# A change to a kernel

A Trainium2 kernel in Tile. Each change is traced through the code before it is run; then its result is given, and at the end why.

## The reference

~~~python
import math
import jax, jax.numpy as jnp
from jax import lax
import numpy as np
D_MODEL = 1024
BATCH = 1
SEQ = 256
DEPTH = 2
N_META = 16
N_MIXERS = 2
POOL_WINDOWS = (2, 4, 8, 16)
N_POOL_GROUPS = len(POOL_WINDOWS)
POOL_GROUP = D_MODEL // N_POOL_GROUPS
DIFF_HEAD_DIM = 64
DIFF_HEADS = D_MODEL // (2 * DIFF_HEAD_DIM)
D_FF = 256 * ((8 * D_MODEL // 3 + 255) // 256)
Q_BLOCK = 128
EPS = 1e-6
N_POOL_LAYERS = (DEPTH + 1) // 2
N_ATTN_LAYERS = DEPTH // 2
kernel_name = 'hybrid_pool_diffattn_macaron'
def rmsnorm(x, g):
    xf = x.astype(jnp.float32)
    y = xf * lax.rsqrt(jnp.mean(xf * xf, axis=-1, keepdims=True) + EPS)
    return (y * g.astype(jnp.float32)).astype(x.dtype)
def swiglu(h, w1, w3, w2):
    return (jax.nn.silu(h @ w1) * (h @ w3)) @ w2
def lambda_init_fn(layer_idx):
    return 0.8 - 0.6 * math.exp(-0.3 * layer_idx)
def causal_multiscale_pool(h, w, b, scale):
    bsz, L, D = h.shape
    hf = h.astype(jnp.float32)
    cs = jnp.pad(jnp.cumsum(hf, axis=1), ((0, 0), (1, 0), (0, 0)))
    hg = hf.reshape(bsz, L, N_POOL_GROUPS, POOL_GROUP)
    csg = cs.reshape(bsz, L + 1, N_POOL_GROUPS, POOL_GROUP)
    t = jnp.arange(L)
    pooled = []
    for g, win in enumerate(POOL_WINDOWS):
        lo = jnp.maximum(t + 1 - win, 0)
        cnt = (t + 1 - lo).astype(jnp.float32)
        pooled.append((csg[:, 1:, g] - csg[:, lo, g]) / cnt[None, :, None])
    pooled = jnp.stack(pooled, axis=2)
    diff = (pooled - hg).astype(h.dtype)
    y = jnp.einsum('blgc,gcd->blgd', diff, w) + b
    return y.reshape(bsz, L, D) * scale
def diff_attention(h, w_qkv, w_o, lq1, lk1, lq2, lk2, subln_g, lambda_init):
    bsz, L, D = h.shape
    H, d = DIFF_HEADS, DIFF_HEAD_DIM
    q, k, v = jnp.split(h @ w_qkv, 3, axis=-1)
    q = q.reshape(bsz, L, H, 2, d)
    k = k.reshape(bsz, L, H, 2, d)
    v = v.reshape(bsz, L, H, 2 * d)
    lam = (jnp.exp(jnp.sum(lq1.astype(jnp.float32) * lk1.astype(jnp.float32)))
           - jnp.exp(jnp.sum(lq2.astype(jnp.float32) * lk2.astype(jnp.float32)))
           + lambda_init)
    n_blk = -(-L // Q_BLOCK)
    Lp = n_blk * Q_BLOCK
    qb = jnp.pad(q, ((0, 0), (0, Lp - L), (0, 0), (0, 0), (0, 0)))
    qb = qb.reshape(bsz, n_blk, Q_BLOCK, H, 2, d).transpose(1, 0, 2, 3, 4, 5)
    key_pos = jnp.arange(L)
    neg = jnp.finfo(jnp.float32).min
    def block(args):
        qi, i = args
        s = jnp.einsum('bqhcd,bkhcd->bhcqk', qi, k).astype(jnp.float32) * (d ** -0.5)
        qpos = i * Q_BLOCK + jnp.arange(Q_BLOCK)
        mask = key_pos[None, :] <= qpos[:, None]
        p = jax.nn.softmax(jnp.where(mask, s, neg), axis=-1)
        a = p[:, :, 0] - lam * p[:, :, 1]
        return jnp.einsum('bhqk,bkhe->bqhe', a.astype(v.dtype), v)
    o = lax.map(block, (qb, jnp.arange(n_blk)))
    o = o.transpose(1, 0, 2, 3, 4).reshape(bsz, Lp, H, 2 * d)[:, :L]
    o = rmsnorm(o, subln_g) * (1.0 - lambda_init)
    return o.reshape(bsz, L, H * 2 * d) @ w_o
def setup_inputs(seed: int = 0) -> dict:
    key = jax.random.key(seed)
    ks = jax.random.split(key, 20)
    f32 = jnp.float32
    nrm = lambda k, s, sc: jax.random.normal(k, s, f32) * sc
    gain = lambda k, s: 1.0 + 0.02 * jax.random.normal(k, s, f32)
    NP, NA = N_POOL_LAYERS, N_ATTN_LAYERS
    return {
        'x': jax.random.normal(ks[0], (BATCH, SEQ, D_MODEL), f32),
        'meta_tokens': nrm(ks[1], (N_META, D_MODEL), 1.0),
        'ffn_norm_pre': gain(ks[2], (DEPTH, 2, D_MODEL)),
        'ffn_norm_post': gain(ks[3], (DEPTH, 2, D_MODEL)),
        'ffn_w1': nrm(ks[4], (DEPTH, 2, D_MODEL, D_FF), D_MODEL ** -0.5),
        'ffn_w3': nrm(ks[5], (DEPTH, 2, D_MODEL, D_FF), D_MODEL ** -0.5),
        'ffn_w2': nrm(ks[6], (DEPTH, 2, D_FF, D_MODEL), D_FF ** -0.5),
        'mix_norm_pre': gain(ks[7], (DEPTH, D_MODEL)),
        'mix_norm_post': gain(ks[8], (DEPTH, D_MODEL)),
        'pool_w': nrm(ks[9], (NP, N_POOL_GROUPS, POOL_GROUP, POOL_GROUP), POOL_GROUP ** -0.5),
        'pool_b': nrm(ks[10], (NP, N_POOL_GROUPS, POOL_GROUP), 0.01),
        'pool_scale': 1.0 + 0.1 * jax.random.normal(ks[11], (NP, D_MODEL), f32),
        'attn_w_qkv': nrm(ks[12], (NA, D_MODEL, 3 * D_MODEL), D_MODEL ** -0.5),
        'attn_w_o': nrm(ks[13], (NA, D_MODEL, D_MODEL), D_MODEL ** -0.5),
        'attn_lambda_q1': nrm(ks[14], (NA, DIFF_HEAD_DIM), 0.1),
        'attn_lambda_k1': nrm(ks[15], (NA, DIFF_HEAD_DIM), 0.1),
        'attn_lambda_q2': nrm(ks[16], (NA, DIFF_HEAD_DIM), 0.1),
        'attn_lambda_k2': nrm(ks[17], (NA, DIFF_HEAD_DIM), 0.1),
        'attn_subln': gain(ks[18], (NA, 2 * DIFF_HEAD_DIM)),
    }
def reference(x, meta_tokens, ffn_norm_pre, ffn_norm_post, ffn_w1, ffn_w3, ffn_w2,
              mix_norm_pre, mix_norm_post, pool_w, pool_b, pool_scale,
              attn_w_qkv, attn_w_o, attn_lambda_q1, attn_lambda_k1, attn_lambda_q2,
              attn_lambda_k2, attn_subln):
    bsz = x.shape[0]
    meta = jnp.broadcast_to(meta_tokens[None].astype(x.dtype), (bsz, N_META, x.shape[-1]))
    h = jnp.concatenate([meta, x], axis=1)
    for i in range(DEPTH):
        f = swiglu(rmsnorm(h, ffn_norm_pre[i, 0]), ffn_w1[i, 0], ffn_w3[i, 0], ffn_w2[i, 0])
        h = h + 0.5 * rmsnorm(f, ffn_norm_post[i, 0])
        hn = rmsnorm(h, mix_norm_pre[i])
        j = i // N_MIXERS
        if i % N_MIXERS == 0:
            m = causal_multiscale_pool(hn, pool_w[j], pool_b[j], pool_scale[j])
        else:
            m = diff_attention(hn, attn_w_qkv[j], attn_w_o[j], attn_lambda_q1[j],
                               attn_lambda_k1[j], attn_lambda_q2[j], attn_lambda_k2[j],
                               attn_subln[j], lambda_init_fn(i))
        h = h + rmsnorm(m, mix_norm_post[i])
        f = swiglu(rmsnorm(h, ffn_norm_pre[i, 1]), ffn_w1[i, 1], ffn_w3[i, 1], ffn_w2[i, 1])
        h = h + 0.5 * rmsnorm(f, ffn_norm_post[i, 1])
    return h[:, N_META:]
_drawn_inputs = setup_inputs
def setup_inputs(seed=0):
    import zlib
    import numpy as np
    out = dict(_drawn_inputs(seed))
    spreads = {}
    factors = {'ffn_norm_post': 3.119,
     'attn_lambda_q1': 200.0,
     'attn_subln': 200.0,
     'mix_norm_pre': 3.01,
     'mix_norm_post': 3.499}
    for name, (base, spread) in spreads.items():
        noise = np.random.default_rng([zlib.crc32(name.encode()), seed]).standard_normal(out[name].shape)
        drawn = base * np.exp(spread * noise) if base else spread * noise
        out[name] = __import__('jax').numpy.asarray(drawn.astype(out[name].dtype))
    for name, factor in factors.items():
        out[name] = (out[name] * factor).astype(out[name].dtype)
    return out
~~~

## The kernel

This version passes the check below. Parts that the changes do not touch are left out, as marked.

~~~python
import math
from contextlib import ExitStack
import concourse.bass as bass
import concourse.tile as tile
from concourse import mybir
from concourse._compat import with_exitstack
from concourse.masks import make_identity
F32 = mybir.dt.float32
F32R = mybir.dt.float32r
AF = mybir.ActivationFunctionType
ALU = mybir.AluOpType
ENG = mybir.EngineType
PSUM = bass.MemoryType.PSUM
P = 128
D = 1024
NK = D // P
NMETA = 16
SEQ = 256
L = NMETA + SEQ
FF = 2816
NB = FF // P
H = 8
HD = 64
EPS = 1e-6
WINDOWS = (2, 4, 8, 16)
NEG = -3.0e38
LAMBDA_INIT = 0.8 - 0.6 * math.exp(-0.3)
UNIT = 1024
W2_CUT = (8, 7, 7)
RAW_BUFS = 6
WT_BUFS = 8
SLACK = 1
EARLY = 3
AHEAD = 1
WARM = 3
ROT = 0
REFILL_POOL = (6, 7)
REFILL = [[0, 0, 0, 0, 1, 1, 2, 2]] * 5
C_FPRE, C_FPOST, C_MPRE, C_MPOST, C_PB, C_PS, C_SUB = 0, 32, 64, 80, 96, 104, 112
C_ALL = 113
class Weights:
    def __init__(self, nc, raw_pool, pool, units):
        self.nc, self.raw_pool, self.pool, self.units = nc, raw_pool, pool, units
        self.raws, self.parts = {}, {}
        self.loaded = self.highs = self.done = self.used = 0
    def _load(self):
        u = self.loaded
        src, n = self.units[u][:2]
        self.raws[u] = self.raw_pool.tile([P, UNIT], F32, tag="raw", name="raw")
        self.nc.sync.dma_start(out=self.raws[u][:, :n], in_=src)
        self.loaded += 1
    def load_ahead(self, upto=10 ** 9):
        while self.loaded < min(len(self.units), self.done + RAW_BUFS, upto):
            self._load()
    def _high(self):
        u = self.highs
        if u == len(self.units):
            return
        self.load_ahead()
        n = self.units[u][1]
        self.highs += 1
        if len(self.units[u]) > 2:
            self.nc.scalar.copy(out=self.units[u][2], in_=self.raws[u][:, :n])
            return
        hi = self.pool.tile([P, UNIT], F32R, tag="whi", name="whi", bufs=WT_BUFS + 1)
        self.nc.scalar.copy(out=hi[:, :n], in_=self.raws[u][:, :n])
        self.parts[u] = [hi, None]
    def split(self, count=1):
        for _ in range(count):
# ... lines 70 to 78 left out
            lo = self.pool.tile([P, UNIT], F32R, tag="wlo", name="wlo")
# ... lines 80 to 83 left out
    def take(self):
        while len(self.units[self.used]) > 2:
            self.used += 1
        u = self.used
        while self.done <= u:
            self.split()
        self.used += 1
        return self.parts.pop(u)
    def refill(self, limit=1, held=0):
        self.split(max(0, min(limit, self.used - held + WT_BUFS - SLACK - self.done)))
@with_exitstack
def trunk(ctx, tc, ht, w13a, w13b, w2t, w2n, wqkva, wqkv, wo, wp, vec, lamv, mask, band, fix, gpost, out):
    nc = tc.nc
    ctx.enter_context(tc.manual_schedule(engines={ENG.PE, ENG.Activation, ENG.DVE, ENG.SP}))
    const = ctx.enter_context(tc.tile_pool(name="const", bufs=1))
    act = ctx.enter_context(tc.tile_pool(name="act", bufs=1))
    raw_pool = ctx.enter_context(tc.tile_pool(name="raw", bufs=RAW_BUFS))
    wt = ctx.enter_context(tc.tile_pool(name="wt", bufs=WT_BUFS))
    tmp = ctx.enter_context(tc.tile_pool(name="tmp", bufs=2))
    units = []
    early = ExitStack()
    bands = early.enter_context(tc.tile_pool(name="bands", bufs=1, side="right")).tile([P, 4, 672], F32R, name="bands")
    def up_units(i, b):
        return [(w13b[i, b - 3, c], 1024) for c in range(2)]
    def ffn_units(i):
        units.extend((w13a[i, k], 768) for k in range(NK))
        for b in range(3, NB):
            units.extend(up_units(i, b))
            if i == 0 and b % 4 == 0 and b < 20:
                units.append((band[:, b // 4 - 1], 672, bands[:, b // 4 - 1]))
        for j in range(NK):
            at = 0
            for m in W2_CUT:
                units.append((w2t[i, j, :, at * P:(at + m) * P], m * P))
                at += m
# ... lines 119 to 131 left out
    h = [act.tile([P, L], F32, name=f"h{j}", tag=f"h{j}") for j in range(NK)]
    vt = const.tile([P, C_ALL], F32, name="vt")
# ... lines 134 to 137 left out
    ones = const.tile([P, P], F32, name="ones")
    nc.gpsimd.memset(ones, -0.5 / D)
    ones_e = const.tile([P, P], F32, name="ones_e")
    nc.gpsimd.memset(ones_e, -0.5 / P)
    eps_c = const.tile([P, 1], F32, name="eps_c")
    nc.gpsimd.memset(eps_c, EPS)
    zero_c = const.tile([P, 1], F32, name="zero_c")
    nc.gpsimd.memset(zero_c, 0.0)
    ident = const.tile([P, P], F32, name="ident")
    make_identity(nc, ident)
    dummy = const.tile([P, 1], F32, name="dummy")
    nc.scalar.activation(out=dummy, in_=eps_c, func=AF.Abs_reciprocal_sqrt)
    half = const.tile([P, 32], F32, name="half")
    pbs = const.tile([P, NK], F32, name="pbs")
    psg = const.tile([P, NK], F32, name="psg")
    subg = const.tile([P, 1], F32, name="subg")
    pbg = const.tile([P, NK], F32, name="pbg")
    fix_t = const.tile([P, 4, NMETA], F32, name="fix_t")
    nc.gpsimd.dma_start(out=fix_t, in_=fix)
    def mm3(out_ap, a, b, start, stop):
        nc.tensor.matmul(out_ap, lhsT=a[0], rhs=b[0], start=start, stop=False)
        nc.tensor.matmul(out_ap, lhsT=a[1], rhs=b[0], start=False, stop=False)
        nc.tensor.matmul(out_ap, lhsT=a[0], rhs=b[1], start=False, stop=stop)
    def wcol(parts, c, n=P):
        return parts[0][:, c:c + n], parts[1][:, c:c + n]
    def xcol(x, lo, hi):
        return x[0][:, lo:hi], x[1][:, lo:hi]
    def warm(bank, operand, count, n=256):
        idle = bank()
        for _ in range(count):
            nc.tensor.matmul(idle[:, :n], lhsT=operand[:, 0:P], rhs=operand[:, 0:n], start=True, stop=True)
    def newton(out, y, s, n, off):
        t = tmp.tile([P, L], F32, tag="nt", name="nt", bufs=1)[:, :n]
        nc.vector.tensor_tensor(t, y, y, ALU.mult)
        nc.vector.scalar_tensor_tensor(t, s, off, t, ALU.add, ALU.mult)
        nc.vector.scalar_tensor_tensor(out, t, 1.5, y, ALU.add, ALU.mult)
    def rsqrt_table(s, n, eps, tag, width=L):
        y = tmp.tile([P, width], F32, tag=f"ny{tag}", name="ny", bufs=1)[:, :n]
        nc.scalar.activation(out=y, in_=s, func=AF.Abs_reciprocal_sqrt, scale=-2.0, bias=eps_c if eps else zero_c)
        return y
    def rsqrt(s, n, eps, tag, width=L, ahead=None):
        y = rsqrt_table(s, n, eps, tag, width)
        if ahead is not None:
            table(ahead, y[:, 0:1])
        newton(y, y, s, n, -0.5 * EPS if eps else 0.0)
        return y
    def table(func, src):
        nc.scalar.activation(out=dummy, in_=src, func=func)
    class Residual:
        def __init__(self, post, gcol):
            self.post, self.g = post, gcol
            self.n = post.n if post else L
            self.sq = [None] * NK
            self.x = [None] * NK
            self.hi = [None] * NK
        def begin(self):
            n = self.n
            for j, (a, b) in enumerate(self.post.ab):
                t = tmp.tile([P, L], F32, tag="rt", name="rt")
                nc.vector.tensor_tensor(t[:, :n], b[:, :n], self.post.y, ALU.mult)
                self.hi[j] = act.tile([P, L], F32R, tag=f"xhi{j}", name="xhi")
                nc.vector.tensor_tensor(self.hi[j][:, :n], a[:, :n], t[:, :n], ALU.add)
            self.post.refine()
            self.product(0)
        def product(self, j):
            n = self.n
            t = tmp.tile([P, L], F32, tag="rt", name="rt")
            nc.vector.tensor_tensor(t[:, :n], self.post.bt[j][:, :n], self.post.r[:, :n], ALU.mult)
            self.t = t
        def tile(self, j):
            n, g = self.n, vt[:, self.g + j:self.g + j + 1]
            hj = h[j][:, :n]
            nc.vector.tensor_tensor(hj, hj, self.t[:, :n], ALU.add)
            hi = self.hi[j]
            if hi is None:
                hi = act.tile([P, L], F32R, tag=f"xhi{j}", name="xhi")
                nc.scalar.mul(out=hi[:, :n], in_=hj, mul=g)
            sq = tmp.tile([P, L], F32, tag="rsq", name="rsq", bufs=3)
            nc.scalar.activation(out=sq[:, :n], in_=hj, func=AF.Square)
            self.sq[j] = sq
            if j < NK - 1:
                self.product(j + 1)
            if j:
                self.square(j - 1)
            lo = act.tile([P, L], F32R, tag=f"xlo{j}", name="xlo")
            nc.vector.scalar_tensor_tensor(lo[:, :n], hj, g, hi[:, :n].bitcast(F32), ALU.mult, ALU.subtract)
            if j == NK - 1:
                self.square(j)
            self.x[j] = (hi, lo)
        def square(self, j):
            n = self.n
            if j == 0:
                return
            acc = tmp.tile([P, L], F32, tag="acc", name="acc")
            prev = self.sq[0] if j == 1 else self.acc
            nc.vector.tensor_tensor(acc[:, :n], prev[:, :n], self.sq[j][:, :n], ALU.add)
            self.acc = acc
    class Start(Residual):
        def begin(self):
            pass
        def tile(self, j):
            hi = act.tile([P, L], F32R, tag=f"xhi{j}", name="xhi")
            lo = act.tile([P, L], F32R, tag=f"xlo{j}", name="xlo")
            g = vt[:, self.g + j:self.g + j + 1]
            nc.scalar.mul(out=hi, in_=h[j], mul=g)
            nc.vector.scalar_tensor_tensor(lo, h[j], g, hi.bitcast(F32), ALU.mult, ALU.subtract)
            sq = tmp.tile([P, L], F32, tag="rsq", name="rsq", bufs=3)
            nc.scalar.activation(out=sq, in_=h[j], func=AF.Square)
            self.sq[j] = sq
            self.x[j] = (hi, lo)
            self.square(j)
    class Post:
        def __init__(self, n, gains, next_gain, ahead=AHEAD):
            self.n, self.gains, self.next, self.ahead, self.acc = n, gains, next_gain, ahead, None
            self.ab = []
            self.bt = [None] * NK
            self.sq = [None] * NK
        def first(self, j):
            if j >= self.ahead:
                return
            n, g = self.n, vt[:, self.next + j:self.next + j + 1]
            a = act.tile([P, L], F32, tag=f"xlo{j}", name="a")
            b = act.tile([P, L], F32, tag=f"xhi{j}", name="b")
            nc.scalar.mul(out=a[:, :n], in_=h[j][:, :n], mul=g)
            nc.scalar.mul(out=b[:, :n], in_=self.bt[j][:, :n], mul=g)
            self.ab.append((a, b))
        def scaled(self, j, y, bias=None):
            self.bt[j] = act.tile([P, L], F32, tag=f"bt{j}", name="bt")
            o, g = self.bt[j][:, :self.n], self.gains[:, j:j + 1]
            if bias is None:
                nc.scalar.mul(out=o, in_=y, mul=g)
            else:
                nc.scalar.activation(out=o, in_=y, func=AF.Identity, scale=g, bias=bias)
        def squared(self, j, y, scale=1.0, bias=0.0, add=True):
            n = self.n
            sq = tmp.tile([P, L], F32, tag="sq", name="sq", bufs=3)
            nc.scalar.activation(out=sq[:, :n], in_=y, func=AF.Square, scale=scale, bias=bias)
            self.sq[j] = sq
            if add and j < NK - 1:
                self.add(j)
        def add(self, j):
            n, sq = self.n, self.sq[j]
            if self.acc is None:
                self.acc = sq
            else:
                acc = tmp.tile([P, L], F32, tag="pacc", name="pacc")
                nc.vector.tensor_tensor(acc[:, :n], self.acc[:, :n], sq[:, :n], ALU.add)
                self.acc = acc
        def rms(self, bank, eps):
            n = self.n
            s = bank()
            nc.tensor.matmul(s[:, :n], lhsT=ones, rhs=self.acc[:, :n], start=True, stop=False)
            nc.tensor.matmul(s[:, :n], lhsT=ones, rhs=self.sq[NK - 1][:, :n], start=False, stop=True)
            self.s, self.off = s[:, :n], -0.5 * EPS if eps else 0.0
            self.y = rsqrt_table(self.s, n, eps, "r1")
        def refine(self):
            self.r = tmp.tile([P, L], F32, tag="r1", name="r1", bufs=1)
            newton(self.r[:, :self.n], self.y, self.s, self.n, self.off)
    def first_blocks(res, us, spans, sums, refill):
        parts = {}
        def go(k, pairs, start=False, stop=False):
            for a, x in pairs:
                for q, n in enumerate(spans):
                    nc.tensor.matmul(us[q][:, :n], lhsT=parts[k][a][:, q * P:(q + 1) * P], rhs=x[:, :n],
                                     start=start, stop=stop)
                start = False
        res.begin()
        ahead = sum(x is not None for x in res.hi)
        for k in range(ahead):
            parts[k] = w.take()
            go(k, [(0, res.hi[k]), (1, res.hi[k])], start=k == 0)
        for k in range(NK):
            res.tile(k)
            hi, lo = res.x[k]
            if k >= ahead:
                parts[k] = w.take()
                go(k, [(0, hi)], start=k == 0)
                if k == NK - 1:
                    sums()
                go(k, [(1, hi)])
            go(k, [(0, lo)], stop=k == NK - 1)
            w.refill(refill[k])
    class Gate:
        def __init__(self, n, r2, pool, per_block):
            self.n, self.r2, self.pool, self.per_block = n, r2, pool, per_block
            self.parts = {}
        def scale(self, u1):
            a = tmp.tile([P, L], F32, tag="ua", name="ua", bufs=3)
            nc.vector.tensor_tensor(a[:, :self.n], u1[:, :self.n], self.r2[:, :self.n], ALU.mult)
            return a
        def silu(self, a):
            self.s = a
            nc.scalar.activation(out=a[:, :self.n], in_=a[:, :self.n], func=AF.Silu)
            return a
        def product(self, b, s, u3):
            n, name = self.n, f"{b}" if self.per_block else ""
            bufs = 1 if self.per_block else 5
            nc.vector.tensor_tensor(s[:, :n], u3[:, :n], s[:, :n], ALU.mult)
            hi = self.pool.tile([P, n], F32R, tag="ghi" + name, name="ghi", bufs=bufs)
            lo = self.pool.tile([P, n], F32R, tag="glo" + name, name="glo", bufs=bufs)
            nc.scalar.copy(out=hi, in_=s[:, :n])
            self.parts[b] = (hi, lo)
            self.left = (lo, s, hi)
        def low(self):
            lo, s, hi = self.left
            nc.vector.tensor_tensor(lo, s[:, :self.n], hi.bitcast(F32), ALU.subtract)
        def group(self, us):
            ss = [self.silu(self.scale(us[2 * b])) for b in range(3)]
            left = []
            for b in range(3):
                self.product(b, ss[b], us[2 * b + 1])
                left.append(self.left)
            w.refill(1)
            for self.left in left:
                self.low()
            w.refill(1)
    def ffn(i, res, ps, post):
        n = L
        def bank():
            return ps.tile([P, 512], F32, tag="bank", name="bank")
        with tc.tile_pool(name=f"ffn{i}", bufs=1, reuse_waits="tile") as gp:
            us = [bank() for _ in range(6)]
            s2 = bank()
            first_blocks(res, us, [n] * 6,
                         lambda: nc.tensor.matmul(s2[:, :n], lhsT=ones, rhs=res.acc, start=True, stop=True), REFILL[i])
            r2 = rsqrt(s2[:, :n], n, True, "r2", ahead=AF.Silu)
            post.acc = tmp.tile([P, L], F32, tag="pacc", name="pacc")
            nc.vector.tensor_scalar(post.acc, s2[:, :n], -0.5 * EPS, -2.0 * EPS * D / P, ALU.add, ALU.mult)
            gate = Gate(n, r2, gp, True)
            gate.group(us)
            for b in range(3, NB):
                u1, u3 = bank(), bank()
                for c, u in enumerate((u1, u3)):
                    parts = w.take()
                    for k in range(NK):
                        mm3(u[:, :n], wcol(parts, k * P), res.x[k], k == 0, k == NK - 1)
                    if c == 0:
                        s = gate.silu(gate.scale(u1))
                        w.refill(2)
                    else:
                        gate.product(b, s, u3)
                        w.refill(1)
                        gate.low()
            table(AF.Abs_reciprocal_sqrt, gate.s[:, 0:1])
            for j in range(NK):
                y = bank()
                b = 0
                for q, m in enumerate(W2_CUT):
                    parts = w.take()
                    for o in range(m):
                        mm3(y[:, :n], wcol(parts, o * P), gate.parts[b], b == 0, b == NB - 1)
                        b += 1
                    if j < NK - 1 or q == 0:
                        w.refill(2)
                post.squared(j, y[:, :n])
                if j < NK - 1:
                    post.scaled(j, y[:, :n])
                    post.first(j)
            post.rms(bank, False)
            post.scaled(NK - 1, y[:, :n])
    def pool_mix(res, ps, post):
        def bank():
            return ps.tile([P, 512], F32, tag="bank", name="bank")
        tok = ((0, P), (P, 2 * P), (2 * P, L))
        rows = (P, P, NMETA)
        z = [[bank() for _ in rows] for _ in range(2)]
        sums = bank()[:, 0:3]
        idle = bank()
        nc.vector.memset(sums, 0.0)
        res.begin()
        def inner(g, kc):
            for ti, m in enumerate(rows):
                x = xcol(res.x[2 * g + kc], *tok[ti])
                mm3(z[g // 2][ti][:m, (g % 2) * 256:(g % 2 + 1) * 256], x,
                    wcol(parts, ((g % 2) * 2 + kc) * 256, 256), kc == 0, kc == 1)
        for j in range(NK):
            res.tile(j)
            if j % 4 == 0:
                parts = w.take()
            inner(j // 2, 0) if j % 2 == 0 else None
            if j == NK - 1:
                for ti, m in enumerate(rows):
                    nc.tensor.matmul(sums[:m, ti:ti + 1], lhsT=res.acc[:, tok[ti][0]:tok[ti][1]], rhs=ones[:, 0:1],
                                     start=True, stop=True)
            inner(j // 2, 1) if j % 2 else None
            warm(lambda: idle, parts[0], WARM)
        r2 = rsqrt(sums, 3, True, "rc", 3)
        warm(lambda: idle, parts[0], 24)
        with tc.tile_pool(name="poolw", bufs=1, reuse_waits="tile") as pw:
            zs = []
            for q in range(2):
                row = []
                for ti, m in enumerate(rows):
                    zhi = pw.tile([P, 512], F32R, tag=f"zhi{q}{ti}", name="zhi")
                    zlo = pw.tile([P, 512], F32R, tag=f"zlo{q}{ti}", name="zlo")
# ... lines 433 to 463 left out
    def attention(res, ap, mask_t, nlam, lam, bank_of):
        lam_t, lp, ls = lam
        def bank():
            return bank_of[0]()
        o_parts = [None] * H
        st = {}
        def evac_q(hh, q):
            qf = ap.tile([P, SEQ], F32, tag="qf", name="qf", bufs=3)
            nc.vector.tensor_tensor(qf, q[:, :SEQ], st["r2"][:, :SEQ], ALU.mult)
            st[hh] = {"q": qf}
        def evac_k(hh, k):
            kf = ap.tile([P, L], F32, tag="kf", name="kf", bufs=3)
            nc.vector.tensor_tensor(kf[:, NMETA:], k[:, :SEQ], st["r2"][:, :SEQ], ALU.mult)
            nc.vector.tensor_tensor(kf[:, :NMETA], k[:, SEQ:L], st["r2"][:, SEQ:L], ALU.mult)
            st[hh]["k"] = kf
        def evac_v(hh, v):
            vf = ap.tile([P, L], F32, tag="vf", name="vf", bufs=3)
            nc.scalar.copy(out=vf, in_=v[:, :L])
            st[hh]["v"] = vf
        def scores(hh):
            qf, kf = st[hh]["q"], st[hh]["k"]
            out_s = []
            for c in range(2):
                rows = slice(c * HD, (c + 1) * HD)
                b = bank()
                nc.tensor.matmul(b[:, 0:144], lhsT=qf[rows, :P], rhs=kf[rows, :144], start=True, stop=True)
                nc.tensor.matmul(b[:, 144:144 + L], lhsT=qf[rows, P:], rhs=kf[rows, :], start=True, stop=True)
                out_s.append(b)
            return out_s
        def vtrans(hh):
            vf = st[hh]["v"]
            b = bank()
            nc.tensor.transpose(b[:, 0:P], vf[:, 0:P], ident)
            nc.tensor.transpose(b[:, P:2 * P], vf[:, P:2 * P], ident)
            nc.tensor.transpose(b[:16, 2 * P:3 * P], vf[:, 2 * P:L], ident)
            vh = ap.tile([P, 3 * P], F32, tag="vh", name="vh", bufs=3)
            rc = st["rc"]
            for c, m in ((0, P), (1, P), (2, 16)):
                nc.scalar.mul(out=vh[:m, c * P:(c + 1) * P], in_=b[:m, c * P:(c + 1) * P], mul=rc[:m, c:c + 1])
            st[hh]["vh"] = vh
        def softmax_max(hh, sb):
            mx = ap.tile([P, 4], F32, tag="mx", name="mx")
            es = []
            for c in range(2):
                for i, (s, m, n) in enumerate(((sb[c][:, 0:144], mask_t[:, 128:L], 144), (sb[c][:, 144:144 + L], mask_t, L))):
                    t = ap.tile([P, n], F32, tag=f"sc{c}{i}", name="sc")
                    nc.vector.tensor_tensor_reduce(out=t, in0=s, in1=m, scale=1.0, scalar=NEG, op0=ALU.add, op1=ALU.max,
                                                   accum_out=mx[:, 2 * c + i:2 * c + i + 1])
                    es.append(t)
            nc.vector.tensor_scalar(mx, mx, -(HD ** -0.5), None, ALU.mult)
            st[hh]["es"] = (es, mx)
        def softmax_exp(hh):
            es, mx = st[hh]["es"]
            sm = ap.tile([P, 4], F32, tag="sm", name="sm")
            for q in range(4):
                nc.scalar.activation(out=es[q], in_=es[q], func=AF.Exp, scale=HD ** -0.5, bias=mx[:, q:q + 1],
                                     accum_out=sm[:, q:q + 1])
            st[hh]["sm"] = sm
        def softmax_mix(hh):
            es, sm = st[hh]["es"][0], st[hh]["sm"]
            nc.vector.reciprocal(sm, sm)
            at = []
            for i in range(2):
                nc.vector.tensor_scalar(es[2 + i], es[2 + i], sm[:, 2 + i:3 + i], nlam, ALU.mult, ALU.mult)
            for i, n in ((0, 144), (1, L)):
                a = ap.tile([P, n], F32, tag=f"a{i}", name="a", bufs=3)
                nc.vector.scalar_tensor_tensor(a, es[i], sm[:, i:i + 1], es[2 + i], ALU.mult, ALU.add)
                at.append(a)
            st[hh]["a"] = at
        def atrans(hh):
            a0, a1 = st[hh]["a"]
            b1, b2 = bank(), bank()
            nc.tensor.transpose(b1[:, 0:P], a0[:, 16:144], ident)
            nc.tensor.transpose(b1[:, P:2 * P], a1[:, 16:144], ident)
            nc.tensor.transpose(b1[:, 2 * P:3 * P], a1[:, 144:272], ident)
            nc.tensor.transpose(b2[:16, 0:P], a0[:, 0:16], ident)
            nc.tensor.transpose(b2[:16, P:2 * P], a1[:, 0:16], ident)
            at = ap.tile([P, 3 * P], F32, tag="at", name="at")
            am = ap.tile([16, 2 * P], F32, tag="am", name="am")
            nc.scalar.copy(out=at, in_=b1[:, 0:3 * P])
            nc.scalar.copy(out=am, in_=b2[:16, 0:2 * P])
            st[hh]["at"] = (at, am)
        def mix(hh):
            vh = st[hh]["vh"]
            at, am = st[hh]["at"]
            o = bank()
            nc.tensor.matmul(o[:, 0:256], lhsT=vh[:, 0:P], rhs=at[:, 0:256], start=True, stop=False)
            nc.tensor.matmul(o[:, P:256], lhsT=vh[:, P:2 * P], rhs=at[:, 256:384], start=False, stop=False)
            nc.tensor.matmul(o[:, 0:256], lhsT=vh[:16, 2 * P:3 * P], rhs=am, start=False, stop=True)
            sq = ap.tile([P, SEQ], F32, tag="osq", name="osq")
            nc.scalar.activation(out=sq, in_=o[:, :SEQ], func=AF.Square)
            st[hh]["o"] = (o, sq)
        def norm(hh):
            n = SEQ
            o, sq = st[hh]["o"]
            s = bank()
            nc.tensor.matmul(s[:, :n], lhsT=ones_e, rhs=sq, start=True, stop=True)
            y = ap.tile([P, SEQ], F32, tag="oy", name="oy")
            nc.scalar.activation(out=y, in_=s[:, :n], func=AF.Ln, scale=-2.0, bias=eps_c)
            nc.scalar.activation(out=y, in_=y, func=AF.Exp, scale=-0.5)
            st[hh]["n"] = (s, y)
        def scale_o(hh):
            n = SEQ
            o = st[hh]["o"][0]
            s, y = st[hh]["n"]
            newton(y, y, s[:, :n], n, -0.5 * EPS)
            of = ap.tile([P, SEQ], F32, tag="of", name="of")
            nc.vector.scalar_tensor_tensor(of, o[:, :SEQ], subg, y, ALU.mult, ALU.mult)
            hi = ap.tile([P, SEQ], F32R, tag=f"ohi{hh}", name="ohi", bufs=1)
            lo = ap.tile([P, SEQ], F32R, tag=f"olo{hh}", name="olo", bufs=1)
            nc.scalar.copy(out=hi, in_=of)
            nc.vector.tensor_tensor(lo, of, hi.bitcast(F32), ALU.subtract)
            o_parts[hh] = (hi, lo)
        us = [bank() for _ in range(6)]
        spans = [SEQ, L, L] * 2
        s2 = bank()
        nc.vector.memset(s2[:, 300:303], 0.0)
        def sums():
            nc.tensor.matmul(s2[:, :L], lhsT=ones, rhs=res.acc, start=True, stop=True)
            for ti, m in enumerate((P, P, NMETA)):
                nc.tensor.matmul(s2[:m, 300 + ti:301 + ti], lhsT=res.acc[:, ti * P:ti * P + m], rhs=ones[:, 0:1],
                                 start=True, stop=True)
        first_blocks(res, us, spans, sums, REFILL[3])
        st["r2"] = rsqrt(s2[:, :L], L, True, "r2")
        st["rc"] = rsqrt(s2[:, 300:303], 3, True, "rc", 3)
        nc.scalar.preload_act_table_set("natural_log_exp_and_others")
        nc.vector.tensor_tensor(lp, lam_t[:, 0::2, :], lam_t[:, 1::2, :], ALU.mult)
        nc.vector.tensor_reduce(ls, lp, mybir.AxisListType.X, ALU.add)
        nc.scalar.activation(out=ls, in_=ls, func=AF.Exp)
        nc.vector.tensor_tensor(nlam, ls[:, 1:2], ls[:, 0:1], ALU.subtract)
        nc.vector.tensor_scalar(nlam, nlam, -LAMBDA_INIT, None, ALU.add)
        for hh in range(2):
            evac_q(hh, us[3 * hh])
            evac_k(hh, us[3 * hh + 1])
            evac_v(hh, us[3 * hh + 2])
        def project(c):
            n = SEQ if c == 0 else L
            b = bank()
            parts = w.take()
            for k in range(NK):
                mm3(b[:, :n], wcol(parts, k * P), xcol(res.x[k], 0, n), k == 0, k == NK - 1)
            return b
        evac_q(2, project(0))
        w.refill(1)
        evac_k(2, project(1))
        sb = scores(0)
# ... lines 610 to 616 left out
        softmax_exp(1)
        w.refill(1)
        softmax_mix(0)
        sb = scores(2)
        vtrans(2)
        softmax_max(2, sb)
        w.refill(2)
        softmax_exp(2)
        softmax_mix(1)
        mixed = {3: (0,), 4: (1,), 5: (2, 3), 6: (4,), 7: (5,)}
        ready = ()
        for hh in range(3, H):
# ... lines 629 to 631 left out
            evac_q(hh, q)
            w.refill(1)
            softmax_mix(hh - 1)
            evac_k(hh, project(1))
            if hh == H - 1:
                for _ in range(ROT):
                    bank()
            ready = mixed[hh]
            for m in ready:
                atrans(m)
            w.refill(2)
            evac_v(hh, project(2))
            for m in ready:
# ... lines 645 to 655 left out
    def attn_out(o_parts, steps, pu, py, post, bank_of):
        atrans, mix, norm, scale_o = steps
        bank_of[0] = lambda: pu.tile([P, 512], F32, tag="u", name="u")
        n = SEQ
        ys, parts = [], []
        for j in range(4):
            ys.append(py.tile([P, 512], F32, tag="y", name="y"))
            parts.append(w.take())
        def heads(j, lo, hi):
            for hh in range(lo, hi):
                mm3(ys[j][:, :n], wcol(parts[j], hh * P), o_parts[hh], hh == 0, hh == H - 1)
        atrans(6)
# ... lines 668 to 678 left out
        for lo in (5, 6):
            for j in range(4):
                heads(j, lo, lo + 1)
        w.refill(2, held=4)
        for j in range(NK):
            if j >= 4:
                ys.append(py.tile([P, 512], F32, tag="y", name="y"))
# ... lines 686 to 689 left out
            if j < NK - 1:
                post.scaled(j, ys[j][:, :n])
                post.first(j)
                w.refill(1, held=max(0, 3 - j))
            if j == 5:
                table(AF.Abs_reciprocal_sqrt, post.bt[5][:, 0:1])
        post.rms(bank_of[0], True)
        post.scaled(NK - 1, ys[NK - 1][:, :n])
    def last_ffn(res, fp, pu, py):
        n = SEQ
        def ubank():
            return pu.tile([P, 512], F32, tag="u", name="u")
        def ybank():
            return py.tile([P, 512], F32, tag="y", name="y")
        gp = fp.tile([P, D], F32, name="gp")
        nc.sync.dma_start(out=gp, in_=gpost)
        us = [ubank() for _ in range(4)] + [ybank() for _ in range(2)]
        s2 = ybank()
        def sums():
            nc.tensor.matmul(s2[:, :n], lhsT=ones, rhs=res.acc[:, :n], start=True, stop=True)
            for t in range(2):
                nc.tensor.matmul(s2[:, 300 + t:301 + t], lhsT=res.acc[:, t * P:(t + 1) * P], rhs=ones[:, 0:1],
                                 start=True, stop=True)
        first_blocks(res, us, [n] * 6, sums, REFILL[4])
        r2 = rsqrt(s2[:, :n], n, True, "r2", ahead=AF.Silu)
        epsb = fp.tile([P, 2], F32, name="epsb")
        nc.vector.tensor_scalar(epsb, s2[:, 300:302], -0.5 * EPS, -2.0 * EPS, ALU.add, ALU.mult)
        gate = Gate(n, r2, fp, False)
        gate.group(us)
        gs = gate.parts
        hn = [fp.tile([P, D], F32, name=f"hn{t}", tag=f"hn{t}") for t in range(2)]
        def down(b):
            parts = w.take()
            g = gs.pop(b)
            for t in range(2):
                for d in range(2):
                    mm3(ys[t][d], xcol(g, t * P, (t + 1) * P), wcol(parts, d * 512, 512), b == 0, b == NB - 1)
        for b in range(3, NB):
            u1, u3 = ybank() if b == 3 else ubank(), ubank()
            for c, u in enumerate((u1, u3)):
                parts = w.take()
                for k in range(NK):
                    mm3(u[:, :n], wcol(parts, k * P), xcol(res.x[k], 0, n), k == 0, k == NK - 1)
                if c == 0:
                    s = gate.silu(gate.scale(u1))
                    w.refill(2)
                else:
                    gate.product(b, s, u3)
                    w.refill(1)
                    gate.low()
            if b == 3:
# ... lines 741 to 750 left out
        last = [(w.take(), gs.pop(b)) for b in range(NB - 3, NB)]
        for t in range(2):
            ms = fp.tile([P, 2], F32, tag="ms", name="ms", bufs=2)
            yg = fp.tile([P, D], F32, tag="yg", name="yg", bufs=2)
            junk = fp.tile([P, 512], F32, tag="junk", name="junk", bufs=2)
            o = fp.tile([P, D], F32, tag="o", name="o", bufs=2)
            for d in range(2):
                y = ys[t][d]
                for q, (parts, g) in enumerate(last):
                    mm3(y, xcol(g, t * P, (t + 1) * P), wcol(parts, d * 512, 512), False, q == 2)
                nc.scalar.activation(out=junk, in_=y, func=AF.Square, scale=1.0 / 32.0, accum_out=ms[:, d:d + 1])
                if d == 0:
                    part = fp.tile([P, 1], F32, tag="part", name="part", bufs=2)
                    nc.vector.tensor_tensor(part, ms[:, 0:1], epsb[:, t:t + 1], ALU.add)
                else:
                    v = fp.tile([P, 1], F32, tag="v", name="v", bufs=2)
                    r = fp.tile([P, 1], F32, tag="r", name="r", bufs=2)
                    q = fp.tile([P, 1], F32, tag="q", name="q", bufs=2)
                    nc.scalar.activation(out=r, in_=ms[:, 1:2], func=AF.Abs_reciprocal_sqrt, bias=part)
                    nc.vector.tensor_scalar(v, ms[:, 1:2], part, -0.5, ALU.add, ALU.mult)
                c = slice(d * 512, (d + 1) * 512)
                nc.vector.scalar_tensor_tensor(yg[:, c], y, 0.5, gp[:, c], ALU.mult, ALU.mult)
            nc.vector.scalar_tensor_tensor(q, r, r, v, ALU.mult, ALU.mult)
            nc.vector.scalar_tensor_tensor(r, q, 1.5, r, ALU.add, ALU.mult)
            for q, (c0, c1) in enumerate(((0, 512), (512, 768), (768, 1024))):
                nc.vector.scalar_tensor_tensor(o[:, c0:c1], yg[:, c0:c1], r, hn[t][:, c0:c1], ALU.mult, ALU.add)
                (nc.scalar if t and q == 1 else nc.sync).dma_start(out=out[t, :, c0:c1], in_=o[:, c0:c1])
    nc.vector.tensor_scalar(half, vt[:, C_FPOST:C_FPOST + 32], 0.5, None, ALU.mult)
    mp0, mp1 = C_MPOST, C_MPOST + NK
    with tc.tile_pool(name="ps", bufs=8, space=PSUM) as ps:
        warm(lambda: ps.tile([P, 512], F32, tag="bank", name="bank"), ones, 11, P)
        post = Post(L, half[:, 0:8], C_MPRE, 0)
        ffn(0, Start(None, C_FPRE), ps, post)
        nc.vector.tensor_tensor(pbs, vt[:, C_PB:C_PB + NK], vt[:, C_PS:C_PS + NK], ALU.mult)
        nc.vector.tensor_tensor(psg, vt[:, C_PS:C_PS + NK], vt[:, mp0:mp1], ALU.mult)
        nc.vector.tensor_tensor(pbg, pbs, vt[:, mp0:mp1], ALU.mult)
        nc.vector.tensor_scalar(subg, vt[:, C_SUB:C_SUB + 1], 1.0 - LAMBDA_INIT, None, ALU.mult)
        res = Residual(post, C_MPRE)
        post = Post(L, psg, C_FPRE + 8)
        pool_mix(res, ps, post)
        early.close()
        res = Residual(post, C_FPRE + 8)
        post = Post(L, half[:, 8:16], C_FPRE + 16)
        ffn(1, res, ps, post)
        res = Residual(post, C_FPRE + 16)
        post = Post(L, half[:, 16:24], C_MPRE + 8)
        ffn(2, res, ps, post)
        res = Residual(post, C_MPRE + 8)
        post = Post(SEQ, vt[:, mp1:mp1 + NK], C_FPRE + 24)
        late = ExitStack()
        ap = late.enter_context(tc.tile_pool(name="attn", bufs=2, reuse_waits="tile"))
        mask_t = ap.tile([P, L], F32, name="mask_t", bufs=1)
        nc.sync.dma_start(out=mask_t, in_=mask)
        lam_t = ap.tile([P, 4, HD], F32, name="lam_t", bufs=1)
        nc.sync.dma_start(out=lam_t, in_=lamv)
        lp = ap.tile([P, 2, HD], F32, name="lp", bufs=1)
        ls = ap.tile([P, 2], F32, name="ls", bufs=1)
        nlam = ap.tile([P, 1], F32, name="nlam", bufs=1)
        bank_of = [lambda: ps.tile([P, 512], F32, tag="bank", name="bank")]
        o_parts, steps = attention(res, ap, mask_t, nlam, (lam_t, lp, ls), bank_of)
    with tc.tile_pool(name="pu", bufs=4, space=PSUM, reuse_waits="tile") as pu, \
            tc.tile_pool(name="py", bufs=4, space=PSUM, reuse_waits="tile") as py:
        attn_out(o_parts, steps, pu, py, post, bank_of)
        late.close()
        with tc.tile_pool(name="ffn3", bufs=1, reuse_waits="tile") as fp:
            last_ffn(Residual(post, C_FPRE + 24), fp, pu, py)
def _layout(x, meta_tokens, ffn_norm_pre, ffn_norm_post, ffn_w1, ffn_w3, ffn_w2, mix_norm_pre, mix_norm_post,
            pool_w, pool_b, pool_scale, attn_w_qkv, attn_w_o, attn_lambda_q1, attn_lambda_k1, attn_lambda_q2,
# ... lines 819 to 821 left out
    def cols(a):
        return np.asarray(a).reshape(-1, P).T
# ... lines 824 to 857 left out
def kernel(**inputs):
# ... lines 859 to 865 left out
    for name, a in laid.items():
        arrays[f"in_{name}"] = a
        args.append(nc.dram_tensor(f"in_{name}", a.shape, mybir.dt.from_np(a.dtype), kind="ExternalInput").ap())
    args.append(nc.dram_tensor("out_0", (2, P, D), F32, kind="ExternalOutput").ap())
# ... lines 870 to 875 left out
~~~

## The check

Each version is built for the chip and then run in the instruction-level simulator with its race detector on. The run must end, and the outputs must be finite and agree with the reference within bounds. A version can fail by a data race, a semaphore race, a deadlock, NaN or inf, wrong values, a read of memory that it has not written, or a refusal by the build. The simulator fills memory that was never written with NaN and refuses most reads of bytes that still belong to an earlier tile. Tile gives a tile its slot at its first write; tiles of one tag take their slots in the order in which the code first writes them, while other ready work may be reordered; a deadlock over slots is found when the kernel is built.

## Change 1, to the kernel above

~~~diff
--- before.py
+++ after.py
@@ -31,9 +31,9 @@
 WT_BUFS = 8
 SLACK = 1
 EARLY = 3
-AHEAD = 1
+AHEAD = (0, 1, 1, 1, 1)
+ORDER = [(0, 1, 2, 3, 4, 5, 6, 7)] * 5
 WARM = 3
-ROT = 0
 REFILL_POOL = (6, 7)
 REFILL = [[0, 0, 0, 0, 1, 1, 2, 2]] * 5
 C_FPRE, C_FPOST, C_MPRE, C_MPOST, C_PB, C_PS, C_SUB = 0, 32, 64, 80, 96, 104, 112
@@ -186,8 +186,9 @@
     class Residual:
         def __init__(self, post, gcol):
             self.post, self.g = post, gcol
+            self.t = self.sq = None
             self.n = post.n if post else L
-            self.sq = [None] * NK
+            self.acc = None
             self.x = [None] * NK
             self.hi = [None] * NK
         def begin(self):
@@ -198,13 +199,14 @@
                 self.hi[j] = act.tile([P, L], F32R, tag=f"xhi{j}", name="xhi")
                 nc.vector.tensor_tensor(self.hi[j][:, :n], a[:, :n], t[:, :n], ALU.add)
             self.post.refine()
-            self.product(0)
         def product(self, j):
             n = self.n
             t = tmp.tile([P, L], F32, tag="rt", name="rt")
             nc.vector.tensor_tensor(t[:, :n], self.post.bt[j][:, :n], self.post.r[:, :n], ALU.mult)
             self.t = t
-        def tile(self, j):
+        def tile(self, j, after=None):
+            if self.t is None:
+                self.product(j)
             n, g = self.n, vt[:, self.g + j:self.g + j + 1]
             hj = h[j][:, :n]
             nc.vector.tensor_tensor(hj, hj, self.t[:, :n], ALU.add)
@@ -214,28 +216,28 @@
                 nc.scalar.mul(out=hi[:, :n], in_=hj, mul=g)
             sq = tmp.tile([P, L], F32, tag="rsq", name="rsq", bufs=3)
             nc.scalar.activation(out=sq[:, :n], in_=hj, func=AF.Square)
-            self.sq[j] = sq
-            if j < NK - 1:
-                self.product(j + 1)
-            if j:
-                self.square(j - 1)
+            self.t = None
+            if after is not None:
+                self.product(after)
+            self.flush()
+            self.sq = sq
             lo = act.tile([P, L], F32R, tag=f"xlo{j}", name="xlo")
             nc.vector.scalar_tensor_tensor(lo[:, :n], hj, g, hi[:, :n].bitcast(F32), ALU.mult, ALU.subtract)
-            if j == NK - 1:
-                self.square(j)
+            if after is None:
+                self.flush()
             self.x[j] = (hi, lo)
-        def square(self, j):
-            n = self.n
-            if j == 0:
+        def flush(self):
+            n, sq, self.sq = self.n, self.sq, None
+            if self.acc is None or sq is None:
+                self.acc = sq
                 return
             acc = tmp.tile([P, L], F32, tag="acc", name="acc")
-            prev = self.sq[0] if j == 1 else self.acc
-            nc.vector.tensor_tensor(acc[:, :n], prev[:, :n], self.sq[j][:, :n], ALU.add)
+            nc.vector.tensor_tensor(acc[:, :n], self.acc[:, :n], sq[:, :n], ALU.add)
             self.acc = acc
     class Start(Residual):
         def begin(self):
             pass
-        def tile(self, j):
+        def tile(self, j, after=None):
             hi = act.tile([P, L], F32R, tag=f"xhi{j}", name="xhi")
             lo = act.tile([P, L], F32R, tag=f"xlo{j}", name="xlo")
             g = vt[:, self.g + j:self.g + j + 1]
@@ -243,11 +245,11 @@
             nc.vector.scalar_tensor_tensor(lo, h[j], g, hi.bitcast(F32), ALU.mult, ALU.subtract)
             sq = tmp.tile([P, L], F32, tag="rsq", name="rsq", bufs=3)
             nc.scalar.activation(out=sq, in_=h[j], func=AF.Square)
-            self.sq[j] = sq
+            self.sq = sq
             self.x[j] = (hi, lo)
-            self.square(j)
+            self.flush()
     class Post:
-        def __init__(self, n, gains, next_gain, ahead=AHEAD):
+        def __init__(self, n, gains, next_gain, ahead):
             self.n, self.gains, self.next, self.ahead, self.acc = n, gains, next_gain, ahead, None
             self.ab = []
             self.bt = [None] * NK
@@ -293,7 +295,7 @@
         def refine(self):
             self.r = tmp.tile([P, L], F32, tag="r1", name="r1", bufs=1)
             newton(self.r[:, :self.n], self.y, self.s, self.n, self.off)
-    def first_blocks(res, us, spans, sums, refill):
+    def first_blocks(res, us, spans, sums, refill, order):
         parts = {}
         def go(k, pairs, start=False, stop=False):
             for a, x in pairs:
@@ -306,17 +308,21 @@
         for k in range(ahead):
             parts[k] = w.take()
             go(k, [(0, res.hi[k]), (1, res.hi[k])], start=k == 0)
-        for k in range(NK):
-            res.tile(k)
+        for i, k in enumerate(order):
+            last = i == NK - 1
+            res.tile(k, None if last else order[i + 1])
             hi, lo = res.x[k]
             if k >= ahead:
                 parts[k] = w.take()
                 go(k, [(0, hi)], start=k == 0)
-                if k == NK - 1:
+                if last:
                     sums()
                 go(k, [(1, hi)])
-            go(k, [(0, lo)], stop=k == NK - 1)
-            w.refill(refill[k])
+            elif last:
+                sums()
+            go(k, [(0, lo)], stop=last)
+            left = [t for t in range(ahead) if t not in order[:i + 1]]
+            w.refill(refill[i], held=len(parts) - left[0] if left else 0)
     class Gate:
         def __init__(self, n, r2, pool, per_block):
             self.n, self.r2, self.pool, self.per_block = n, r2, pool, per_block
@@ -359,7 +365,7 @@
             us = [bank() for _ in range(6)]
             s2 = bank()
             first_blocks(res, us, [n] * 6,
-                         lambda: nc.tensor.matmul(s2[:, :n], lhsT=ones, rhs=res.acc, start=True, stop=True), REFILL[i])
+                         lambda: nc.tensor.matmul(s2[:, :n], lhsT=ones, rhs=res.acc, start=True, stop=True), REFILL[i], ORDER[i])
             r2 = rsqrt(s2[:, :n], n, True, "r2", ahead=AF.Silu)
             post.acc = tmp.tile([P, L], F32, tag="pacc", name="pacc")
             nc.vector.tensor_scalar(post.acc, s2[:, :n], -0.5 * EPS, -2.0 * EPS * D / P, ALU.add, ALU.mult)
@@ -411,7 +417,7 @@
                 mm3(z[g // 2][ti][:m, (g % 2) * 256:(g % 2 + 1) * 256], x,
                     wcol(parts, ((g % 2) * 2 + kc) * 256, 256), kc == 0, kc == 1)
         for j in range(NK):
-            res.tile(j)
+            res.tile(j, j + 1 if j < NK - 1 else None)
             if j % 4 == 0:
                 parts = w.take()
             inner(j // 2, 0) if j % 2 == 0 else None
@@ -583,7 +589,7 @@
             for ti, m in enumerate((P, P, NMETA)):
                 nc.tensor.matmul(s2[:m, 300 + ti:301 + ti], lhsT=res.acc[:, ti * P:ti * P + m], rhs=ones[:, 0:1],
                                  start=True, stop=True)
-        first_blocks(res, us, spans, sums, REFILL[3])
+        first_blocks(res, us, spans, sums, REFILL[3], ORDER[3])
         st["r2"] = rsqrt(s2[:, :L], L, True, "r2")
         st["rc"] = rsqrt(s2[:, 300:303], 3, True, "rc", 3)
         nc.scalar.preload_act_table_set("natural_log_exp_and_others")
@@ -633,9 +639,6 @@
             w.refill(1)
             softmax_mix(hh - 1)
             evac_k(hh, project(1))
-            if hh == H - 1:
-                for _ in range(ROT):
-                    bank()
             ready = mixed[hh]
             for m in ready:
                 atrans(m)
@@ -710,7 +713,7 @@
             for t in range(2):
                 nc.tensor.matmul(s2[:, 300 + t:301 + t], lhsT=res.acc[:, t * P:(t + 1) * P], rhs=ones[:, 0:1],
                                  start=True, stop=True)
-        first_blocks(res, us, [n] * 6, sums, REFILL[4])
+        first_blocks(res, us, [n] * 6, sums, REFILL[4], ORDER[4])
         r2 = rsqrt(s2[:, :n], n, True, "r2", ahead=AF.Silu)
         epsb = fp.tile([P, 2], F32, name="epsb")
         nc.vector.tensor_scalar(epsb, s2[:, 300:302], -0.5 * EPS, -2.0 * EPS, ALU.add, ALU.mult)
@@ -779,24 +782,24 @@
     mp0, mp1 = C_MPOST, C_MPOST + NK
     with tc.tile_pool(name="ps", bufs=8, space=PSUM) as ps:
         warm(lambda: ps.tile([P, 512], F32, tag="bank", name="bank"), ones, 11, P)
-        post = Post(L, half[:, 0:8], C_MPRE, 0)
+        post = Post(L, half[:, 0:8], C_MPRE, AHEAD[0])
         ffn(0, Start(None, C_FPRE), ps, post)
         nc.vector.tensor_tensor(pbs, vt[:, C_PB:C_PB + NK], vt[:, C_PS:C_PS + NK], ALU.mult)
         nc.vector.tensor_tensor(psg, vt[:, C_PS:C_PS + NK], vt[:, mp0:mp1], ALU.mult)
         nc.vector.tensor_tensor(pbg, pbs, vt[:, mp0:mp1], ALU.mult)
         nc.vector.tensor_scalar(subg, vt[:, C_SUB:C_SUB + 1], 1.0 - LAMBDA_INIT, None, ALU.mult)
         res = Residual(post, C_MPRE)
-        post = Post(L, psg, C_FPRE + 8)
+        post = Post(L, psg, C_FPRE + 8, AHEAD[1])
         pool_mix(res, ps, post)
         early.close()
         res = Residual(post, C_FPRE + 8)
-        post = Post(L, half[:, 8:16], C_FPRE + 16)
+        post = Post(L, half[:, 8:16], C_FPRE + 16, AHEAD[2])
         ffn(1, res, ps, post)
         res = Residual(post, C_FPRE + 16)
-        post = Post(L, half[:, 16:24], C_MPRE + 8)
+        post = Post(L, half[:, 16:24], C_MPRE + 8, AHEAD[3])
         ffn(2, res, ps, post)
         res = Residual(post, C_MPRE + 8)
-        post = Post(SEQ, vt[:, mp1:mp1 + NK], C_FPRE + 24)
+        post = Post(SEQ, vt[:, mp1:mp1 + NK], C_FPRE + 24, AHEAD[4])
         late = ExitStack()
         ap = late.enter_context(tc.tile_pool(name="attn", bufs=2, reuse_waits="tile"))
         mask_t = ap.tile([P, L], F32, name="mask_t", bufs=1)
~~~

### Trace

1. Hunks in order.
   - Constants: `AHEAD` becomes a 5-tuple, `ORDER` (five identity permutations) is added and `ROT` is removed.
   - `Residual.__init__`: `self.t` is added, `sq` goes from a list to one slot, and `acc` starts as None.
   - `begin`: loses `self.product(0)` (tag `rt`, DVE).
   - `tile`: takes `after`, issues a product if none is pending, and replaces `square` by `flush` (tags `rsq`, `acc`).
   - `Start.tile`: same signature, `flush` at the end.
   - `Post.__init__`: `ahead` has no default now.
   - `first_blocks`: loops over `order`, has a new `elif last: sums()`, and `w.refill` gets `held`.
   - Callers: `ffn`, attention and `last_ffn` pass `ORDER[...]`, `pool_mix` passes `after`, the `ROT` loop goes, and five `Post` calls pass `AHEAD[...]`.

2. Names. Is any removed or retyped name still read?
   - `ROT` was read only in the deleted loop, which ran `range(0)`, so no bank allocation disappears with it.
   - `AHEAD` as a scalar was read only in the old default. All five `Post(...)` calls now give a number: 0, 1, 1, 1, 1. Before, the first was given 0 and the rest took 1, so the values agree.
   - `square` has no printed caller left.
   - `res.sq[...]` was indexed only inside `square` and `tile`. `post.sq` is a separate list of class `Post` and is unchanged.
   - `ORDER[i]` is read with i = 0, 1, 2 in `ffn`, then 3 and 4, within five entries.
   - The left-out parts of `_layout`, `attn_out`, `kernel`, `last_ffn`, `pool_mix` and `split` are not guessed at.

3. The pending product, first trip. With `begin` no longer issuing it, who writes `self.t` before `nc.vector.tensor_tensor(hj, hj, self.t[:, :n], ALU.add)`?
   - `__init__` sets `self.t = self.sq = None`, so `tile(0, 1)` meets `if self.t is None: self.product(j)` with j = 0, which writes a fresh `rt` tile from `bt[0]` and `post.r`.
   - `post.r` was written by `self.post.refine()` in `begin`. The add then reads that tile.
   - Next `self.t = None` and `self.product(1)`: the second `rt` tile.
   - Middle trip, `tile(4, 5)`: `self.t` is the product for 4, consumed, then the product for 5.
   - Last trip, `tile(7, None)`: product 7 is consumed and no new one is made.
   - Each tile thus adds its own index's product exactly once.

4. `rt` slots (2). In `begin` with one ahead pair, one `rt` tile is written and read; then product 0, product 1 and so on alternate. Product j+1 is written after product j's read in program order, with product j-1's reader older still. The order of first writes within the tag is what it was, because nothing between `begin` and `tile(0)` takes `rt`.

5. DVE order has moved in one place. In `first_blocks` the ahead loop `parts[k] = w.take()` now precedes product 0, and `take` may call `split`, which fills a `wlo` tile. Can this close a cycle under `manual_schedule`?
   - Any split there needs a raw load, the ScalarE copy into `whi`, and slots released by earlier weight users on PE.
   - None of these needs product 0: product 0 feeds `hj`, then the Square, then `lo`, and these feed PE work issued after the ahead `go`.
   - The ahead `go(k, [(0, res.hi[k]), (1, res.hi[k])])` needs `res.hi[0]`, written in `begin` before the split.
   - So PE's head of queue depends only on DVE work placed earlier. The move delays product 0 at most. Part of `split` is left out, but its position relative to product 0 is harmless on the printed dependencies.

6. `flush`, run by hand in `Residual`. Could `self.acc = sq` wipe a sum with None when `sq is None`?
   - Tile 0: `sq` None and `acc` None, so `acc` stays None; then `self.sq = sq0`; `after` is 1, so no second flush.
   - Tile 1: flush takes sq0 and `acc` becomes sq0; then `self.sq = sq1`.
   - Tile 2: acc = sq0 + sq1.
   - Tile 4: acc gains sq3.
   - Tile 7: the first flush adds sq6, then `self.sq = sq7`, `lo` is issued, and `if after is None: self.flush()` adds sq7.
   - The wiping branch would need a populated `acc` with an empty `sq`. That never arises, as every tile from 0 on stores a square before the next flush.
   - The final sum has all eight terms.

7. `rsq` has 3 buffers. sq0 is held through tile 2's add. Tile 2 writes sq2 as the third slot before its flush reads sq0 and sq1. Tile 3's sq3 needs sq0's slot, and its last reader, the add in tile 2, is already issued ahead of it. ScalarE waits only on that older DVE instruction, so no slot deadlock follows. `acc` (two slots) alternates: the add writes a new tile while reading the prior one, whose predecessor has no later reader.

8. `Start`. `tile(j, after)` ignores `after`; `self.sq = sq` then `self.flush()`. Tile 0 sets acc = sq0, tile 1 gives sq0 + sq1, tile 7 the full sum. `h[j]`, `hi` and `lo` are untouched. `begin` is `pass` and `product` is never called, so `post` being None is not dereferenced; `__init__` keeps `post.n if post else L`.

9. `first_blocks` accumulation flags.
   - For `Start`, `ahead` = 0: k = 0 takes a unit, `go(0, [(0, hi)], start=True)` opens each of the six banks, and k = 7 issues `sums()`, then `(1, hi)`, then `(0, lo)` with `stop=last`.
   - With ahead = 1: the ahead loop opens with `start=k == 0`; i = 0 skips the `if k >= ahead` arm; `elif last` is false, so only `(0, lo)` is issued.
   - For k = 1 to 7, `start=k == 0` is false.
   - One opening matmul per bank and one closing, as the Trainium skill's PSUM page asks of a group's first matmul.
   - `sums()` is called once, at k = 7, after `res.tile(7, None)` completed `acc`. The `elif last` call would need 7 < ahead, which is not met.
   - Unit k meets tile k, since `order` is identity and `take` is sequential.

10. `held`. For ahead = 0, `range(0)` gives an empty `left` and held 0. For ahead = 1, at i = 0 `order[:1]` is (0,), so `left` is empty, and likewise later. The conditional expression parses as `(len(parts) - left[0]) if left else 0`, so `left[0]` is not read. `refill[i]` equals the old `refill[k]`: 0,0,0,0,1,1,2,2. The weight stream's pace is unaltered, and with it the `whi`/`wlo` slot schedule.

11. `pool_mix`. Its residual comes from the ahead-0 post, so `hi` is made inside `tile`. `begin` issues only `refine`, then `tile(0, 1)` issues product 0 straight after, the same DVE sequence as before. The sums matmuls at j = 7 follow `res.tile(7, None)`, whose second flush has set `res.acc`. Shapes are full `L` = 272 and the token slices end at 272.

12. The attention and last-layer residuals. For attention, post.n is L = 272 and `sums` reads `res.acc[:, :L]` columns, all written. For `last_ffn`, n = SEQ = 256: squares and `acc` are written on `:256`, and `sums` reads `res.acc[:, :n]` and slices up to 256. No column past the written range is read.

13. Weighing. The change is a generalisation whose constants reproduce the earlier instruction streams, except that product 0 slides behind any split in the ahead loop. The riskiest new access is the read of `self.t` in `tile(0)`, closed by `if self.t is None: self.product(j)` with `post.r` from `refine`. What remains open is a left-out line reading an old attribute. The expectation is that the version passes.

Verdict before the run: it passes the check (chance of passing: 95 in 100).

### Result

The version passed the check.

## Why change 1 passed

A near version gave wrong values:

~~~text
output 0 (1, 256, 1024): relative error 7.093e-02 (under 2e-2 is asked for); farthest at (0, 172, 594): -4.678767204284668 for -1.5463736057281494
~~~

From that version to this one:

~~~diff
--- before.py
+++ after.py
@@ -220,5 +220,5 @@
             if after is not None:
                 self.product(after)
-                self.flush()
+            self.flush()
             self.sq = sq
             lo = act.tile([P, L], F32R, tag=f"xlo{j}", name="xlo")
~~~

The squares are now held for one tile in a single slot, `self.sq`, so the easiest break is overwriting a square before it has been added. In `Residual.tile` the unconditional `self.flush()` stands just before `self.sq = sq`. In the last tile, where `after` is None, it adds the square of tile 6. Then `self.sq` takes tile 7's square and the second call, under `if after is None:`, adds that one. All eight squares reach `acc`.

The near version has that first call inside `if after is not None:`. Tiles 0 to 6 are unaffected. In tile 7 the call is skipped, `self.sq = sq` replaces tile 6's square, and the closing flush adds only tile 7's: seven of eight terms. `sums()` and the matmuls of `pool_mix` then pass a mean square that is too small, so the normalising factor comes out too large. Every `Residual` is hit; `Start` has its own `tile` and is spared.

Nothing unwritten is read and the only difference in the work is one missing add per `Residual`, so the run ends with finite wrong values, as the message says: relative error 7.093e-02 against 2e-2. The message names no tile; the link rests on the two versions differing only in that call's place. The rule is in the code: flush before overwriting.

On a chip. No chip run of this version is shown, and a pass in the simulator leaves that open.

The trace in hindsight. The forecast was right. Step 6 decided it: it ran tile 7 by hand, with "the first flush adds sq6" and then the second adding sq7, which is exactly what the near version loses. Step 3 closed the other moved value, the pending product. Step 5 rested partly on the left-out body of `split`, and step 13 left open an unseen read of an old attribute; the pass settles both for this build and simulator run.

To carry over. When a list of per-tile values becomes a single delayed slot, run the last trip by hand and check that the held value is consumed before the slot is overwritten, and the final value after it.
